# A change to a kernel

A Trainium2 kernel in raw Bass. Each change is traced through the code before it is run; then its result is given, and at the end why.

## The inputs

From the reference program:

~~~python
D_MODEL = 1024
BATCH = 1
SEQ = 256
DEPTH = 2
DEC_BATCH = 8
DEC_SEQ = 4
PAST_LEN = 1024
PAGE_SIZE = 128
N_EVEN = (DEPTH + 1) // 2
N_ODD = DEPTH // 2
HEAD_DIM = 64
N_Q_HEADS = 8
N_KV_HEADS = 2
Q_PER_KV = N_Q_HEADS // N_KV_HEADS
ROT_DIM = HEAD_DIM // 4
ROPE_THETA = 500000.0
N_IDX_HEADS = 4
IDX_DIM = 64
TOPK_MAX = 256
Q_BLOCK = 128
ATTN_DIM = N_Q_HEADS * HEAD_DIM
KV_DIM = N_KV_HEADS * HEAD_DIM
CONV_DIM = D_MODEL // 2
CONV_W = 3
IN_EVEN_SIZES = (ATTN_DIM, KV_DIM, KV_DIM, N_IDX_HEADS * IDX_DIM, IDX_DIM, N_IDX_HEADS, CONV_DIM, CONV_DIM, CONV_DIM)
IN_EVEN_DIM = sum(IN_EVEN_SIZES)
IN_EVEN_SPLITS = tuple(int(c) for c in np.cumsum(IN_EVEN_SIZES)[:-1])
OUT_EVEN_DIM = ATTN_DIM + CONV_DIM
RWKV_HEAD = 64
RWKV_HEADS = D_MODEL // RWKV_HEAD
LORA_W = 64
LORA_A = 64
LORA_G = 128
GN_EPS = 64e-5
D_FF = 2816
N_EXPERTS = 8
TOP_K_EXPERTS = 2
RMS_EPS = 1e-6
kernel_name = 'dsa_shortconv_rwkv7_moe_step'
~~~

The reference program's inputs, by name, type and shape:

~~~text
x_prompt: float32 [1, 256, 1024]
x_sample: float32 [8, 4, 1024]
cache_k: float32 [1, 80, 128, 2, 64]
cache_v: float32 [1, 80, 128, 2, 64]
cache_idx_k: float32 [1, 80, 128, 64]
state_conv: float32 [1, 8, 2, 512]
state_shift: float32 [1, 8, 1024]
state_wkv: float32 [1, 8, 16, 64, 64]
page_table: int32 [8, 8]
norm_mix_even: float32 [1, 1024]
w_in_even: float32 [1, 1024, 2628]
conv_w: float32 [1, 3, 512]
w_out_even: float32 [1, 1024, 1024]
norm_ffn_even: float32 [1, 1024]
ffn_gate: float32 [1, 1024, 2816]
ffn_up: float32 [1, 1024, 2816]
ffn_down: float32 [1, 2816, 1024]
norm_mix_odd: float32 [1, 1024]
rwkv_mu: float32 [1, 6, 1024]
rwkv_w_rkv: float32 [1, 3, 1024, 1024]
rwkv_w0: float32 [1, 1024]
rwkv_w1: float32 [1, 1024, 64]
rwkv_w2: float32 [1, 64, 1024]
rwkv_a0: float32 [1, 1024]
rwkv_a1: float32 [1, 1024, 64]
rwkv_a2: float32 [1, 64, 1024]
rwkv_g1: float32 [1, 1024, 128]
rwkv_g2: float32 [1, 128, 1024]
rwkv_k_k: float32 [1, 1024]
rwkv_k_a: float32 [1, 1024]
rwkv_r_k: float32 [1, 16, 64]
rwkv_ln_w: float32 [1, 1024]
rwkv_ln_b: float32 [1, 1024]
rwkv_w_o: float32 [1, 1024, 1024]
norm_ffn_odd: float32 [1, 1024]
moe_router: float32 [1, 1024, 8]
moe_gate: float32 [1, 8, 1024, 2816]
moe_up: float32 [1, 8, 1024, 2816]
moe_down: float32 [1, 8, 2816, 1024]
norm_final: float32 [1024]
~~~

## The kernel

This version passes the check below. Parts that the changes do not touch are left out, as marked.

~~~python
from contextlib import ExitStack
import numpy as np
import concourse.bass as bass
from concourse import mybir
F32 = mybir.dt.float32
I32 = mybir.dt.int32
U32 = mybir.dt.uint32
ALU = mybir.AluOpType
ACT = mybir.ActivationFunctionType
AX = mybir.AxisListType
P = 128
D = 1024
KC = D // P
TP = 256
NB, TS = 8, 4
NS = NB * TS
T = TP + NS
TILES = ((0, 128), (128, 128), (256, NS))
HD = 64
# ... lines 20 to 26 left out
NE = 8
RH = 16
POOL_ROWS = 48
CH = 64
# ... lines 31 to 33 left out
GN_EPS = 64e-5
# ... lines 35 to 38 left out
RING = 11
SLOT = 1024
SBUF_END = 229344
FH = FF // 2
# ... lines 43 to 46 left out
Q0, K0, V0, IQ0, IK0, IW0, CB0, CC0, CH0 = 0, 512, 640, 768, 1024, 1088, 1092, 1604, 2116
VEC_NAMES = ["norm_mix_even", "norm_ffn_even", "norm_mix_odd", "norm_ffn_odd", "mu", "rwkv_w0", "rwkv_a0",
             "rwkv_k_k", "rwkv_k_a", "rwkv_r_k", "rwkv_ln_w"]
VEC = {}
_at = 0
for _n in VEC_NAMES:
    VEC[_n] = _at
# ... lines 54 to 76 left out
        for half in (0, 8):
# ... lines 78 to 127 left out
        self.items = []
    def add(self, name, pieces, freed_by, value):
        self.items.append((name, pieces, freed_by, value))
def build(nc, I, O):
    ctx = ExitStack()
    place = [16512]
    def sbt(name, shape, dtype=F32, at=None):
        n = int(np.prod(shape[1:])) * 4
        n = (n + 31) // 32 * 32
        if at is None:
            at = place[0]
            place[0] += n
        assert at + n <= 229344, (name, at + n)
        t = nc.alloc_sbuf_tensor_at(name, list(shape), dtype, offset=at)
        ends[name] = at + n
        starts[name] = at
        return t
    ends, starts = {}, {}
    def sem(name):
        return ctx.enter_context(nc.semaphore(name))
    ring = [sbt(f"ring{i}", [P, SLOT]) for i in range(RING)]
    cst = sbt("cst", [P, NCOL])
    C = {k: cst[:, a:b] for k, (a, b) in COL.items()}
    vecT = sbt("vecT", [P, 2 * P + 64])
    xT = sbt("xT", [P, KC, T])
    ms = sbt("ms", [P, T])
    rs = sbt("rs", [P, T])
    arena = place[0]
    bk = [nc.alloc_psum_tensor(f"bk{i}", [P, 512], F32) for i in range(8)]
# ... lines 157 to 218 left out
    place[0] = arena
# ... lines 220 to 225 left out
    place[0] = arena
    gT = sbt("gT", [P, KC, T])
# ... lines 228 to 230 left out
    lwT = sbt("lwT", [P, KC, T])
# ... lines 232 to 234 left out
    vT = sbt("vT", [P, KC, T])
# ... lines 236 to 240 left out
    AR = sbt("AR", [P, KC, 2 * T], at=starts["xn2"])
# ... lines 242 to 251 left out
    Sp = sbt("Sp", [P, 2, KC, HD])
# ... lines 253 to 256 left out
    gst = sbt("gst", [P, 3, RH])
    gst2 = sbt("gst2", [P, 3, RH])
    HEADS = [P, 2, 2, KC]
    L = sbt("L", HEADS + [CH], at=starts["t1"])
    Y = sbt("Y", HEADS + [CH], at=starts["cum"])
    X = sbt("X", HEADS + [CH], at=starts["aT"])
    M = sbt("M", HEADS + [CH], at=starts["mx"])
    Cj = [sbt(f"Cj{i}", HEADS + [CH], at=starts[n]) for i, n in enumerate(("lwT", "cumx"))]
    GK = sbt("GK", HEADS + [P], at=starts["rT"])
    AW = sbt("AW", HEADS + [P], at=starts["lwT"])
    BG = sbt("BG", HEADS + [P], at=starts["mx"])
    TU = sbt("TU", HEADS + [P], at=starts["BK"])
    Vt = sbt("Vt", HEADS + [CH], at=starts["aT"])
    Kt = sbt("Kt", HEADS + [CH], at=starts["t1"])
    FT = sbt("FT", [P, NCH - 1, KC, P], at=starts["lwT"])
# ... lines 272 to 277 stand in the diff
    Sn = sbt("Sn", [P, NB // 2, RH * HD], at=starts["ring0"] + 16384)
    BKm = sbt("BKm", [P, KC, NB, HD], at=starts["ring0"] + 16384)
# ... lines 280 to 287 left out
    WY = sbt("WY", [P, KC, HD], at=small + 8192)
    Zs = sbt("Zs", [P, KC, HD], at=small + 10240)
# ... lines 290 to 296 stand in the diff
    pick = sbt("pick", [P, 3, CAP], at=starts["xn3"] + 8448 + 2 * 4224)
    y_out = sbt("y_out", [P, 3, D], at=starts["xn3"])
# ... lines 299 to 309 left out
    sel = sbt("sel", [P, 3, NE])
    comb = sbt("comb", [P, 3, NE])
    gates = sbt("gates", [P, 3, 2])
    NIT = NE * (T // CAP)
    rank = sbt("rank", [P, 3, NIT])
    share = sbt("share", [P, 3, NIT])
    blocks_f = sbt("blocks_f", [1, 4])
    blocks = sbt("blocks", [1, 1], I32)
    ssf = sbt("ssf", [P, 3])
# ... lines 319 to 331 left out
    slot_in = [sem(f"slot_in{i}") for i in range(RING)]
    out_done = sem("out_done")
    dve_chain, pool_chain = sem("dve_chain"), sem("pool_chain")
# ... lines 335 to 338 left out
    sq_ok, ssq_mm, ms_ok, sd_ok, xn_ok = sem("sq_ok"), sem("ssq_mm"), sem("ms_ok"), sem("sd_ok"), sem("xn_ok")
# ... lines 340 to 343 left out
    turn_mm, turn_ok = sem("turn_mm"), sem("turn_ok")
# ... lines 345 to 357 left out
    om_mm, om_ok = sem("om_mm"), sem("om_ok")
# ... lines 359 to 365 left out
    d_mm, d_act, d_dve, s_ok = (sem(n) for n in ("delta_mm", "delta_act", "delta_dve", "state_ok"))
# ... lines 367 to 374 stand in the diff
    up_mm, hp_ok = sem("up_mm"), sem("hp_ok")
    ye_ok, sc_mm, sc_ok, piece_use = (sem(n) for n in ("ye_ok", "sc_mm", "sc_ok", "piece_use"))
    fin_ok = sem("fin_ok")
    plan = Plan()
# ... lines 379 to 381 left out
    def add_cols(name, w, cols, freed_by, value):
        n = sum(c for _, c in cols)
        pieces, at = [], 0
        for c0, c in cols:
            def dst(s, at=at, c=c, n=n):
# ... lines 387 to 391 left out
    IN_JOBS = [("ik", [(IK0, 64), (IK0, 64)]), ("iq0", [(IQ0, 128)]), ("iq1", [(IQ0 + 128, 128)]), ("k", [(K0, 128)])]
# ... lines 393 to 416 left out
    for q in range(FC // 2):
        for w in (gate0, up0):
            for half in range(2):
                src = w[512 * half:512 * half + 512, 256 * q:256 * q + 256].rearrange("(k p) n -> p k n", p=P)
                plan.add(f"gu{q}", [(slot4, src)], gu_mm, 2 * q + 2)
    for half in range(2):
# ... lines 423 to 435 left out
    landed, _sum = [], [0] * RING
# ... lines 437 to 445 left out
    for ph in PHASES:
        USES_AT.append(USES_AT[-1] + (NM if ph.startswith("down") else KC) - 1)
    USES_E = USES_AT[-1]
    def piece_free(n):
        e, ph, i = n // (6 * KC), n // KC % 6, n % KC
# ... lines 451 to 454 left out
        half = int(name[-1])
# ... lines 456 to 463 left out
        def link(ins):
            count[0] += 1
            ins.then_inc(s, 1)
            eng.wait_ge(s, count[0])
        return link
    mm = nc.tensor.matmul
    def half_(i):
        return slice(HD * i, HD * i + HD)
# ... lines 472 to 481 left out
    def banked(i):
        return bk[i][:].rearrange("p (h t) -> p h t", h=KC)
    def banked4(i):
        return bk[i][:].rearrange("p (h t) -> p h t", h=4)
    GRP = ((0, 1), (2, 3), (4, 5))
    DELTA = ["V0", "V1", "b0", "b1", "b2", "b3", "G00", "G01", "G10", "G11", "A0", "A1", "W0", "W1", "B0", "B1", "K0", "K1",
             "R0", "R1", "T00", "T01", "T10", "T11", "F0", "F1", "F3", "D01", "D23", "y0", "y1", "c1", "c2", "c3"]
    bank_of = {n: GRP[(20 + i) % 3] for i, n in enumerate(DELTA)}
# ... lines 490 to 496 stand in the diff
                     "T00", "T01", "T10", "T11", "F0", "F1", "F3", "D01", "c1", "c2", "c3"])
# ... lines 498 to 504 stand in the diff
            eng.wait_ge(d_act, da_at[name])
        if name in dd_at:
            eng.wait_ge(d_dve, dd_at[name])
    def turned_s(eng, name):
        if name in sa_at:
            eng.wait_ge(sm_act, sa_at[name])
        if name in sd_at:
            eng.wait_ge(sm_dve, sd_at[name])
    def rms_act(act, n, src, square):
        for c in range(KC):
            nc.scalar.activation(square[:, c], src[:, c], ACT.Square).then_inc(sq_ok, 1)
        act.wait_ge(ms_ok, n + 1)
        nc.scalar.activation(rs[:], ms[:], ACT.Sqrt).then_inc(sd_ok, 1)
    def rms_pe(pe, n, square, bank=0):
# ... lines 519 to 522 left out
    def rms_factor(dve, link, n, bank=0):
# ... lines 524 to 527 left out
    def rms_dve(dve, link, n, src, gain, dst):
        rms_factor(dve, link, n)
        for c in range(KC):
            nc.vector.scalar_tensor_tensor(dst[:, c], src[:, c], vecT[:, gain + c:gain + c + 1], rs[:],
                                           ALU.mult, ALU.mult).then_inc(xn_ok, 1)
# ... lines 533 to 536 left out
    def paged(pool, dst, b, table, landed):
        pool.indirect_dma_start(dst[:, b].rearrange("p u d -> p (u d)"), None, page_rows(table),
                                bass.IndirectOffsetOnAxis(ap=pg_row[:, b:b + 1], axis=0)).then_inc(landed, 16)
    @block.sync
    def _(sp):
        HEAD_COLS = COL["row16"][1]
        sp.dma_start(cst[:, 0:HEAD_COLS], I["consts"][:, 0:HEAD_COLS]).then_inc(ident_in, 16)
        sp.dma_start(x_rows[0:NS, 2, :], I["x_sample"].rearrange("b t d -> (b t) d")).then_inc(x_in, 16)
# ... lines 545 to 548 left out
        sp.dma_start(cst[:, HEAD_COLS:], I["consts"][:, HEAD_COLS:]).then_inc(cst_in, 16)
        sp.dma_start(pair_c[:], I["pairings"]).then_inc(cst_in, 16)
        for n, (name, pieces, freed_by, value) in enumerate(plan.items):
# ... lines 552 to 571 stand in the diff
        def piece_load(n):
            e, ph, i = n // (6 * KC) % NE, n // KC % 6, n % KC
            name, half = PHASES[ph], int(PHASES[ph][-1])
            if name.startswith("down"):
                src = I["moe_down"][0, e][half * FH:(half + 1) * FH, :].rearrange("(p m) d -> p (m d)", p=P)
                src = src[:, FH * i:FH * (i + 1)]
            else:
                w = I["moe_gate" if name.startswith("gate") else "moe_up"][0, e]
                src = w[P * i:P * (i + 1), half * FH:(half + 1) * FH]
            sp.dma_start(parts[ph % 3][:, FH * i:FH * (i + 1)], src).then_inc(piece_in(ph % 3, i)[0], 16)
# ... lines 582 to 587 stand in the diff
            for n in range(AHEAD, 6 * KC * NE + AHEAD):
                if n < 3 * KC:
                    sp.wait_ge(down_mm, blk * (2 * NE) + FC)
                else:
                    done, first, per, value = piece_free(n - 3 * KC)
                    sp.wait_ge(done, blk * per + (first + value))
                piece_load(n)
        for n in range(KC):
            i, q = n // 4, n % 4
            sp.wait_ge(fin_ok, i + 1)
            landed_, base, step = piece_in(i, 2 * q)
            sp.wait_ge(landed_, n_blocks * (2 * NE * step) + (base + step))
# ... lines 600 to 605 left out
    def _(pe):
        def project(pe, weights_n, rhs, out):
            w = weights(pe, weights_n)[:, :].rearrange("p (k n) -> p k n", k=KC)
            for k in range(KC):
                last = mm(out, w[:, k], rhs[:, k], start=k == 0, stop=k == KC - 1)
            return last
        pe.wait_ge(ident_in, 16)
        pe.wait_ge(vec_in, 16)
        nc.tensor.transpose(bk[0][:, 0:P], vec_rows[:, 0, :], C["ident"])
        nc.tensor.transpose(bk[0][:, P:P + 84], vec_rows[0:84, 1, :], C["ident"][0:84, 0:84])
# ... lines 616 to 666 left out
                last = nc.tensor.transpose(bk[(0, 5)[half]][:, m * P:(m + 1) * P], k_pages[:, b, 4 * half + m], C["ident"])
# ... lines 668 to 697 left out
        for i, (t0, tn) in enumerate(TILES):
# ... lines 699 to 707 left out
        for i, (t0, tn) in enumerate(TILES):
# ... lines 709 to 762 left out
        for i, (t0, tn) in enumerate(TILES):
            for m, part in enumerate((rp[:, RK], raw[:, 8], rp[:, RIK])):
                last = nc.tensor.transpose(bk[1 + i][0:tn, m * P:(m + 1) * P], part[:, t0:t0 + tn], C["ident"])
# ... lines 766 to 818 left out
        n0 = len(IN_JOBS) + 1
# ... lines 820 to 828 left out
        def spread(g):
            if g == 0:
                pe.wait_ge(sel_ok, 2)
            else:
                pe.wait_ge(att_ok, 1)
            mm(bk[0][:, SEL_S:SEL_S + TS], C["sel_spread"][:, g * P:(g + 1) * P], sel_new[:], start=True, stop=True)
            for s in (1, 2, 3, 0):
                last = mm(bk[s][:, 0:SEL_S], C["sel_spread"][NS * s:NS * s + NS, g * P:(g + 1) * P],
                          sc4[NS * s:NS * s + NS, 0:SEL_S], start=True, stop=True)
            last.then_inc(spread_mm, 1)
# ... lines 839 to 847 left out
                last = nc.tensor.transpose(bk[o][0:w_, at:at + P], att_s[:, g, n * P:n * P + w_], C["ident"])
# ... lines 849 to 876 left out
            last = nc.tensor.transpose(bk[4][0:2 + 2 * NB, c * P:(c + 1) * P], u_last[:, c], C["ident"])
# ... lines 878 to 881 left out
            last = nc.tensor.transpose(bk[2][:, P * g:P * g + P], o_rows[:, g], C["ident"])
# ... lines 883 to 893 left out
            last = nc.tensor.transpose(bk[0][:, P * a:P * a + P], os_rows[:, a], C["ident"])
# ... lines 895 to 911 left out
        for half in range(2):
# ... lines 913 to 943 left out
            last = nc.tensor.transpose(bk[(5, 0)[c // 4]][0:1 + NB, (c % 4) * P:(c % 4 + 1) * P], e_last[:, c], C["ident"])
# ... lines 945 to 1019 left out
                last = nc.tensor.transpose(bk[(x, y)[hp // 4]][:, (hp % 4) * P:(hp % 4 + 1) * P], src(hp), C["ident"])
# ... lines 1021 to 1042 left out
        for hp in range(KC):
# ... lines 1044 to 1080 left out
        for ph in range(2):
# ... lines 1082 to 1093 left out
        for i, (name, before) in enumerate((("B0", "A1"), ("B1", "W0"), ("K0", "W1"), ("K1", "B0"))):
# ... lines 1095 to 1112 left out
                    last = nc.tensor.transpose(bk[6 + hp % 2][:, b2 * P:(b2 + 1) * P], Sn[:, b2, P * hp:P * hp + P], C["ident"])
# ... lines 1114 to 1130 left out
        for half in range(2):
# ... lines 1132 to 1141 left out
        for hp in range(KC):
# ... lines 1143 to 1147 left out
        for n, name in enumerate(("D01", "D23")):
# ... lines 1149 to 1158 left out
            last.then_inc(d_mm, 1)
            if n == 0:
                turned_s(pe, "S3")
                for hp in range(KC):
                    for b in range(NB):
                        for par in range(2):
                            new = lambda x: x.rearrange("p (a t) -> p a t", a=2)[:, :, TS * b:TS * b + TS]
                            last = mm(new(bk[6 + par][half_(par), hp * 2 * NS:(hp + 1) * 2 * NS]),
# ... lines 1167 to 1175 stand in the diff
                        for cc in range(2):
                            par, r = cc ^ ph, half_(cc)
# ... lines 1178 to 1182 left out
        def chain(c, part):
            x = bank_of[f"c{c}"]
            for i in range(4):
                for par in range(2):
                    hp = 4 * (par ^ part) + i
                    last = mm(bk[x[par ^ part]][half_(par), i * CH:(i + 1) * CH], FT[half_(par), c - 1, hp, 0:CH],
                              Sp[half_(par), (c - 1) % 2, hp], start=True, stop=True)
            return last
        def from_state(c):
            p2, r = c // 2, half_(c % 2)
            for hp in range(KC):
                for par in range(2):
                    last = mm(bk[bank_of[f"y{p2}"][par]][r, hp * CH:(hp + 1) * CH], FT[half_(par), c - 1, hp, CH:P],
                              Sp[half_(par), (c - 1) % 2, hp], start=False, stop=True, skip_group_check=True)
# ... lines 1197 to 1268 stand in the diff
            for k in range(KC):
                last = mm(bk[1][0:tn, NE * i:NE * i + NE], xn3[:, k, t0:t0 + tn], w_rt[:, k], start=k == 0, stop=k == KC - 1)
        last.then_inc(lg_mm, 1)
        for m in range(12):
            src, i, half = (xn3, xT)[m // 6], m // 2 % 3, m % 2
            t0, tn = TILES[i]
# ... lines 1275 to 1293 stand in the diff
                for i in range(3):
                    last = mm(gate_bk[c // 4][:, (c % 4) * CAP:(c % 4 + 1) * CAP], xr[:, i, c * P:(c + 1) * P],
                              pick[:, i], start=i == 0, stop=i == 2)
            last.then_inc(xe_mm, 1)
        def scatter(blk, e, g):
# ... lines 1299 to 1304 left out
            t0, tn = TILES[i]
# ... lines 1306 to 1342 left out
        def expert(blk, e):
# ... lines 1344 to 1371 left out
            for i, (t0, tn) in enumerate(TILES):
                last = nc.tensor.transpose(gate_bk[2][0:CAP, t0:t0 + tn], give[0:tn, i], C["ident"][0:tn, 0:tn])
            last.then_inc(gt_mm, 1)
# ... lines 1375 to 1381 stand in the diff
            for e in range(NE):
# ... lines 1383 to 1386 left out
    def _(act):
        act.wait_ge(small_dve, done_at["ones"])
# ... lines 1389 to 1391 left out
        for c in range(KC):
            act.wait_ge(xT_mm, c + 1)
            nc.scalar.copy(xT[:, c], bk[1 + c % 4][:, 0:T]).then_inc(xT_ok, 1)
        act.wait_ge(small_dve, done_at["ones"])
        act.wait_ge(xT_mm, KC)
        for i, (t0, tn) in enumerate(TILES):
# ... lines 1398 to 1432 left out
        for i, (t0, tn) in enumerate(TILES):
# ... lines 1434 to 1441 left out
        for i, (t0, tn) in enumerate(TILES):
# ... lines 1443 to 1455 left out
        for name, m, w_ in (("k", 0, P), ("v", 1, P), ("idx_k", 2, HD)):
# ... lines 1457 to 1588 left out
        for par in range(2):
# ... lines 1590 to 1597 left out
        for i, name in enumerate(("B0", "B1", "K0", "K1")):
            act.wait_ge(d_mm, d_at[name])
            dst = (BG[:, i % 2, :, 0:4, 0:CH], Kt[:, i % 2, :, 0:4])[i // 2]
# ... lines 1601 to 1626 left out
        for par in range(2):
            last = nc.scalar.copy(WY[half_(par), 0:4], banked4(6)[0:2 * NS, :, HD * par:HD * par + HD])
        last.then_inc(sm_act, 1)
        def out_rows(p2):
# ... lines 1631 to 1633 left out
            last.then_inc(d_act, 1)
        act.wait_ge(d_mm, d_at["y0"])
        out_rows(0)
        act.wait_ge(sm_mm, sm_at["U"])
        for par in range(2):
            r = slice(HD * par, HD * par + NS)
            last = nc.scalar.copy(Zs[r], banked(6 + par)[r])
# ... lines 1641 to 1674 stand in the diff
            for i in range(2):
                last = nc.scalar.copy(xe[:, 4 * i:4 * i + 4].rearrange("p k c -> p (k c)"), gate_bk[i][:, 0:4 * CAP])
# ... lines 1677 to 1700 left out
        for i, (t0, tn) in enumerate(TILES):
# ... lines 1702 to 1706 left out
    def _(dve):
        link = chained(dve, dve_chain)
        V = nc.vector
# ... lines 1710 to 1727 left out
            last = V.tensor_scalar(diag[:, i], C["ident"], rstd[:, i:i + 1], None, ALU.mult)
# ... lines 1729 to 1903 left out
        for half in range(2):
# ... lines 1905 to 2007 left out
        for par in range(2):
# ... lines 2009 to 2013 left out
        V.tensor_tensor(Ys[:], Ys[:], per_head(C["ident64"][:, 0:NS]), ALU.add).then_inc(sm_dve, 1)
# ... lines 2015 to 2035 left out
        for par in range(2):
# ... lines 2037 to 2060 left out
            V.tensor_tensor(FT[:, c - 1, h, 0:CH], banked4(i)[:, :, 0:CH], per_head(C["ident64"], 4), ALU.add)
            return V.tensor_tensor(FT[:, c - 1, h, CH:P], banked4(i)[:, :, CH:P], AR[:, h, TP + CH * c:TP + CH * c + CH], ALU.add)
        for half in range(2):
# ... lines 2064 to 2072 left out
        V.tensor_tensor(Sp[:, 0], banked(bank_of["D01"][0]), decay(0), ALU.mult).then_inc(s_ok, 1)
        dve.wait_ge(s_ok, 1)
        V.tensor_copy(gst[0:1, 2, 0:1], Sp[0:1, 0, 0, 0:1]).then_inc(d_dve, 1)
        dve.wait_ge(sm_mm, sm_at["E"])
        V.tensor_copy(W2v[HD:P], banked(7)[HD:P]).then_inc(sm_dve, 1)
        dve.wait_ge(sm_mm, sm_at["F"])
        for par in range(2):
            last = V.tensor_copy(WY[half_(par), 4:8], banked4(7)[0:2 * NS, :, HD * par:HD * par + HD])
        last.then_inc(sm_dve, 1)
        def next_state(c):
            dve.wait_ge(d_mm, d_at[f"c{c}"])
            turned(dve, ("D01", "D23", "D23")[c - 1])
            for i in range(2):
                last = V.tensor_tensor(D1[:, c, 4 * i:4 * i + 4], bk[bank_of[f"c{c}"][i]][:, 0:4 * HD].rearrange(
                    "p (h v) -> p h v", h=4), D1[:, c, 4 * i:4 * i + 4], ALU.add)
# ... lines 2088 to 2151 stand in the diff
            link(V.tensor_copy(lg[r, i], bk[1][r, NE * i:NE * i + NE]))
            link(V.max(top_v[r, i], lg[r, i]))
# ... lines 2154 to 2161 left out
        V.tensor_copy(blocks_f[0:1, 0:1], gates[0:1, 0, 1:2]).then_inc(gx_ok, 1)
        dve.wait_ge(gx_ok, 2)
        for i, (t0, tn) in enumerate(TILES):
# ... lines 2165 to 2168 left out
            link(V.tensor_scalar(comb[r, i], hot1[r, i], gates[r, i, 0:1], None, ALU.mult))
            link(V.scalar_tensor_tensor(comb[r, i], hot2[r, i], gates[r, i, 1:2], comb[r, i], ALU.mult, ALU.add))
# ... lines 2171 to 2183 stand in the diff
            link(V.tensor_tensor(blocks_f[0:1, 1:2], blocks_f[0:1, 1:2], blocks_f[0:1, 2:3], ALU.add))
        V.tensor_copy(blocks[:], blocks_f[0:1, 1:2]).then_inc(blocks_ok, 1)
# ... lines 2186 to 2246 left out
        for i, (t0, tn) in enumerate(TILES):
# ... lines 2248 to 2250 left out
    def _(pool):
        link = chained(pool, pool_chain)
        G = nc.gpsimd
# ... lines 2254 to 2322 left out
        G_ = nc.gpsimd
# ... lines 2324 to 2356 left out
        pool.wait_ge(sm_mm, sm_at["L"])
# ... lines 2358 to 2362 left out
        pool.wait_ge(sm_mm, sm_at["S3"])
        pool.wait_ge(sm_act, sa_at["B"])
        for hp in range(KC):
            G_.tensor_tensor(BKm[:, hp], BKs[:, hp].unsqueeze(1).broadcast_to([P, NB, HD]),
                             C["sample_row"].unsqueeze(2).broadcast_to([P, NB, HD]), ALU.mult).then_inc(sm_pool, 1)
        pool.wait_ge(sm_mm, sm_at["E"])
# ... lines 2369 to 2374 stand in the diff
          "rwkv_g2", "rwkv_w_o", "moe_router", "moe_gate", "moe_up", "moe_down", "norm_final"]
OUTPUTS = [("y_prompt", (1, TP, D)), ("y_sample", (NB, TS, D)), ("k_prompt", (1, 1, TP, NKV, HD)),
# ... lines 2377 to 2391 left out
def kernel(**inputs):
# ... lines 2393 to 2395 left out
    arrays, I, O = {}, {}, {}
    for name, a in laid_out(inputs).items():
        arrays[f"in_{name}"] = a
        I[name] = nc.dram_tensor(f"in_{name}", a.shape, mybir.dt.from_np(a.dtype), kind="ExternalInput").ap()
    for name, shape in OUTPUTS:
        O[name] = nc.dram_tensor(f"out_{name}", shape, F32, kind="ExternalOutput").ap()
# ... lines 2402 to 2404 left out
~~~

## The check

Each version is built for the chip and then run in the instruction-level simulator with its race detector on. The run must end, and the outputs must be finite and agree with the reference within bounds. A version can fail by a data race, a semaphore race, a deadlock, NaN or inf, wrong values, a read of memory that it has not written, or a refusal by the build. The simulator fills memory that was never written with NaN and refuses most reads of bytes that still belong to an earlier tile. The race detector takes semaphore waits and drains, with what follows from them, as order. Queue order serves between TensorE's matmuls and transposes, except in the row-tile case below; on another engine it does not order a compute instruction's write after an earlier compute instruction's read, whatever the distance. It also counts as data races, when nothing orders them, two engines on one PSUM bank and 32-partition quadrant, reads included; two matmuls from different row tiles of one tiling mode into one bank and quadrant; and two Pool instructions in which different Q7 cores both read or both write the same 16 partitions, the cores being counted from each operand's start partition. A wait on an engine's compute instruction covers its earlier compute instructions. Most reads of SBUF or PSUM bytes last written under another tensor's name are refused, padding included.

## Change 1, to the kernel above

~~~diff
--- before.py
+++ after.py
@@ -272,6 +272,12 @@
     D1 = sbt("D1", [P, NCH, KC, HD], at=starts["cum"])
     y_rows = sbt("y_rows", [P, 3, D], at=starts["mx"])
     gsq = sbt("gsq", [P, 3, D], at=starts["BK"])
+    y_s = y_rows[:, 2, 0:4 * HD]
+    gsq_s = gsq[:, 2, 0:4 * HD]
+    z = sbt("z", [P, 3, T], at=starts["lwT"])
+    RO_AT = [starts["AR"] + 4 * SLOT * i for i in range(2)] + [starts["GK"] + 4 * SLOT * i for i in range(4)] + \
+        [starts["Vt"] + 4 * SLOT * i for i in range(2)]
+    ro = [sbt(f"ro{c}", [P, SLOT], at=RO_AT[c]) for c in range(KC)]
     st_rows = sbt("st_rows", [HD, RH, HD], at=starts["t1"])
     small = starts["ring0"] + 2 * 16384
     Ss = sbt("Ss", [P, KC, NB * HD], at=starts["ring0"])
@@ -290,7 +296,8 @@
     assert small + 12288 <= starts["ring0"] + RING * 4 * SLOT
     place[0] = arena
     xn3 = sbt("xn3", [P, KC, T])
-    sq3 = sbt("sq3", [P, KC, T])
+    place[0] += 4 * KC * T
+    sq3 = sbt("sq3", [P, KC, T], at=starts["lwT"])
     hidT = sbt("hidT", [P, 2, 3, FQ], at=starts["xn3"])
     hp = sbt("hp", [P, 3, FQ], at=starts["xn3"] + 8448)
     sg2 = sbt("sg2", [P, 3, FQ], at=starts["xn3"] + 8448 + 4224)
@@ -367,8 +374,7 @@
     sm_mm, sm_act, sm_dve, sm_pool = (sem(n) for n in ("sample_mm", "sample_act", "sample_dve", "sample_pool"))
     sn_in, ws_out = sem("sn_in"), sem("ws_out")
     st_out, s6_in = sem("pieces3"), sem("pieces2")
-    gn_ok, gn_act, yT_mm, oT_ok = (sem(n) for n in ("gn_ok", "gn_act", "yT_mm", "oT_ok"))
-    gns_ok, gnq_ok = sem("gns_ok"), sem("gnq_ok")
+    gn_dve, gn_act, gn_pool, yT_mm, oT_ok, oT_pool = (sem(n) for n in ("gn_dve", "gn_act", "gn_pool", "yT_mm", "oT_ok", "oT_pool"))
     tk_mm, tk_ok, lg_mm, gx_ok, sel2_ok = (sem(n) for n in ("tk_mm", "tk_ok", "lg_mm", "gx_ok", "sel2_ok"))
     rt_in, rank_mm, blocks_ok = sem("rt_in"), sem("rank_mm"), sem("blocks_ok")
     pick_ok, xe_mm, xe_ok, gt_mm, gt_ok = (sem(n) for n in ("pick_ok", "xe_mm", "xe_ok", "gt_mm", "gt_ok"))
@@ -490,7 +496,7 @@
     bank_of["c2"] = bank_of["c3"] = bank_of["c1"]
     counted = lambda names: {n: i + 1 for i, n in enumerate(names)}
     d_at = counted(["V0", "V1", "b0", "b1", "b2", "b3", "G00", "G01", "G10", "G11", "A0", "A1", "W0", "W1", "B0", "B1", "K0",
-                    "K1", "R0", "R1", "T00", "T01", "T10", "T11", "F0", "F1", "F3", "D01", "D23", "c1", "y0", "c2", "c3", "y1"])
+                    "K1", "R0", "R1", "T00", "T01", "T10", "T11", "F0", "F1", "F3", "D01", "D23", "c1", "c2", "y0", "y1", "c3"])
     da_at = counted(["V0", "V1", "A0", "A1", "W0", "W1", "B0", "B1", "K0", "K1", "T00", "T01", "T10", "T11", "D01", "D23",
                      "y0", "y1"])
     dd_at = counted(["b0", "b1", "b2", "b3", "G00", "G01", "G10", "G11", "A0", "A1", "B0", "B1", "K0", "K1", "R0", "R1",
@@ -498,7 +504,15 @@
     sm_at = counted(["V", "G", "L", "M", "Y", "B", "S0", "S1", "S2", "S3", "E", "F", "H", "U", "y"] +
                     [f"K{h}" for h in range(KC)])
     sa_at = counted(["V", "M", "B", "S0", "S1", "S2", "S3", "E", "F", "U"] + [f"K{h}" for h in range(KC)])
-    sd_at = counted(["G", "L", "Y", "S0", "S1", "S2", "S3", "E", "F", "H", "y"] + [f"K{h}" for h in range(KC)])
+    sd_at = counted(["G", "L", "Y", "S0", "S1", "S2", "S3", "E", "F", "H", "y"])
+    K_BANKS = [(6, 7)] * 4 + [(4, 5), (6, 7)] * 2
+    gd_at = counted(["m0", "m2", "c2", "m1", "c1", "v0", "v2", "r0", "v1", "r2", "n2", "r1", "n1", "cleared"])
+    ga_at = counted(["q0", "q2", "q1", "s0", "s2", "s1", "z2", "z5", "z7"])
+    gp_at = counted(["vb", "c0", "n0"])
+    ON_POOL = (2, 5, 7)
+    oT_at = {c: (oT_pool, ON_POOL.index(c) + 1) if c in ON_POOL else
+             (oT_ok, [k for k in range(KC) if k not in ON_POOL].index(c) + 1) for c in range(KC)}
+    yT_bank = lambda c: 2 + c % 6
     sp_at = counted(["Z", "hat"] + [f"m{h}" for h in range(KC)] + [f"d{h}" for h in range(KC)])
     def turned(eng, name):
         if name in da_at:
@@ -552,20 +566,26 @@
             if n >= RING:
                 old = plan.items[n - RING]
                 sp.wait_ge(old[2], old[3])
-            if n == len(plan.items) - KC:
+            c = n - (len(plan.items) - KC)
+            if c == 0:
                 sp.wait_ge(job_mm, NIN + 48)
                 for b in range(NB):
                     sp.dma_start(Sn[half_(b % 2), b // 2].rearrange("p (h k) -> p h k", h=RH),
                                  I["state_wkv"][0, b].rearrange("h v k -> v h k")).then_inc(sn_in, 16)
-                for hp in range(KC):
-                    turned_s(sp, f"K{hp}")
-                    for par in range(2):
-                        sp.dma_start(O["wkv_sample"][0, :, 2 * hp + par].rearrange("b v k -> v b k"),
-                                     Ss[half_(par), hp].rearrange("p (b k) -> p b k", b=NB)).then_inc(ws_out, 16)
-                sp.wait_ge(ws_out, 16 * RH)
+                sp.wait_ge(sm_mm, sm_at["E"])
+                turned(sp, "F3")
+            if c == 2:
+                sp.wait_ge(d_mm, d_at["y0"])
             for view, src in pieces:
-                sp.dma_start(view(ring[n % RING]), src).then_inc(slot_in[n % RING], 16)
-        sp.wait_ge(oT_ok, KC)
+                sp.dma_start(view(ring[n % RING] if c < 0 else ro[c]), src).then_inc(slot_in[n % RING], 16)
+        def new_state(hp):
+            turned_s(sp, f"K{hp}")
+            for par in range(2):
+                sp.dma_start(O["wkv_sample"][0, :, 2 * hp + par].rearrange("b v k -> v b k"),
+                             Ss[half_(par), hp].rearrange("p (b k) -> p b k", b=NB)).then_inc(ws_out, 16)
+        for hp in range(2):
+            new_state(hp)
+        sp.wait_ge(om_mm, KC + 2)
         sp.wait_ge(out_done, 16 * (OUT_1 + 1))
         sp.dma_start(w_rt[:], I["moe_router"][0].rearrange("(k p) e -> p k e", p=P)).then_inc(rt_in, 16)
         sp.dma_start(gain_f[:], I["norm_final"].partition_broadcast(P)).then_inc(rt_in, 16)
@@ -582,6 +602,9 @@
         AHEAD = 2 * KC
         for n in range(AHEAD):
             piece_load(n)
+        for hp in range(2, KC):
+            new_state(hp)
+        sp.wait_ge(ws_out, 16 * RH)
         sp.wait_ge(blocks_ok, 1)
         n_blocks = sp.value_load(blocks[0:1, 0:1], min_val=1, max_val=T // CAP)
         with sp.Fori(0, n_blocks) as blk:
@@ -1167,9 +1190,7 @@
                                       Ss[half_(par), hp, HD * b:HD * b + HD], new(AR[half_(par), hp, 2 * TP:2 * T]),
                                       start=True, stop=True)
                 last.then_inc(sm_mm, 1)
-        turned(pe, "F3")
-        turned(pe, "D01")
-        for ph in range(2):
+        def products(ph):
             for p2 in range(2):
                 for hp in range(KC):
                     for term in range(2):
@@ -1197,72 +1218,101 @@
             return last
         turned_s(pe, "E")
         turn_s(W2v, 2 * NS).then_inc(sm_mm, 1)
+        turned(pe, "F3")
+        turned(pe, "D01")
+        products(0)
         turned(pe, "D23")
         pe.wait_ge(s_ok, 1)
         chain(1, 0)
+        chain(1, 1).then_inc(d_mm, 1)
+        products(1)
         turned_s(pe, "F")
         for hp in range(KC):
             for par in range(2):
                 last = mm(bk[6 + par][HD * par:HD * par + NS, hp * HD:(hp + 1) * HD], Gs[half_(par), hp, 0:NS],
                           Zs[half_(par), hp], start=True, stop=True)
         last.then_inc(sm_mm, 1)
-        chain(1, 1).then_inc(d_mm, 1)
-        from_state(1).then_inc(d_mm, 1)
         pe.wait_ge(s_ok, 2)
         chain(2, 0)
+        chain(2, 1).then_inc(d_mm, 1)
         turned_s(pe, "H")
         for hp in range(KC):
             for par in range(2):
                 r = slice(HD * par, HD * par + NS)
                 last = mm(bk[6 + par][r, hp * HD:(hp + 1) * HD], Ys[r, hp], Ws[r, hp], start=True, stop=True)
         last.then_inc(sm_mm, 1)
-        chain(2, 1).then_inc(d_mm, 1)
+        from_state(1).then_inc(d_mm, 1)
         from_state(2)
-        pe.wait_ge(s_ok, 3)
-        chain(3, 0)
         turned_s(pe, "U")
         for hp in range(KC):
             for par in range(2):
                 last = mm(bk[6 + par][half_(par), hp * HD:(hp + 1) * HD], Gs[half_(par), hp], Zs[half_(par), hp],
                           start=True, stop=True)
         last.then_inc(sm_mm, 1)
+        pe.wait_ge(s_ok, 3)
+        from_state(3).then_inc(d_mm, 1)
+        chain(3, 0)
         chain(3, 1).then_inc(d_mm, 1)
-        from_state(3).then_inc(d_mm, 1)
-        for hp in range(KC):
-            turned_s(pe, f"K{hp - 1}" if hp else "y")
+        def new_state(hp):
             pe.wait_ge(sm_pool, sp_at[f"d{hp}"])
             for b in range(NB):
                 for par in range(2):
                     r = half_(par)
-                    mm(bk[6 + par][r, b * HD:(b + 1) * HD], Ss[r, hp, HD * b:HD * b + HD], C["ident64"][r],
+                    mm(bk[K_BANKS[hp][par]][r, b * HD:(b + 1) * HD], Ss[r, hp, HD * b:HD * b + HD], C["ident64"][r],
                        start=b == 0, stop=False, skip_group_check=True)
             for par in range(2):
                 r = half_(par)
-                last = mm(bk[6 + par][r, :], Zs[r, hp], BKm[r, hp].rearrange("p b k -> p (b k)"),
+                last = mm(bk[K_BANKS[hp][par]][r, :], Zs[r, hp], BKm[r, hp].rearrange("p b k -> p (b k)"),
                           start=False, stop=True, skip_group_check=True)
             last.then_inc(sm_mm, 1)
-        pe.wait_ge(s_ok, 4)
-        turned(pe, "c3")
-        for hp in range(KC):
-            last = nc.tensor.transpose(bk[bank_of["c3"][hp // 4]][0:HD, (hp % 4) * P:(hp % 4 + 1) * P], Sp[:, 1, hp], C["ident"])
-        last.then_inc(turn_mm, 1)
-        pe.wait_ge(gn_ok, 3)
-        pe.wait_ge(turn_ok, 4)
+        turned_s(pe, "y")
+        new_state(0)
+        turned_s(pe, "K0")
+        new_state(1)
+        def turn_y(c, i):
+            t0, tn = TILES[i]
+            if i < 2:
+                return nc.tensor.transpose(bk[yT_bank(c)][:, t0:t0 + tn], y_rows[:, i, c * P:(c + 1) * P], C["ident"])
+            r = slice(NS * (c // 2), NS * (c // 2) + NS)
+            return nc.tensor.transpose(bk[yT_bank(c)][:, t0:t0 + tn], y_s[r, P * (c % 2):P * (c % 2) + P], C["ident"][r, r])
+        pe.wait_ge(gn_pool, gp_at["n0"])
+        pe.wait_ge(gn_dve, gd_at["n2"])
+        for c in range(4):
+            turn_y(c, 0)
+            turn_y(c, 2)
+        pe.wait_ge(gn_dve, gd_at["n1"])
         for c in range(KC):
             if c >= 4:
-                pe.wait_ge(oT_ok, c - 3)
-            for i, (t0, tn) in enumerate(TILES):
-                last = nc.tensor.transpose(bk[2 + c % 4][:, t0:t0 + tn], y_rows[0:tn, i, c * P:(c + 1) * P],
-                                           C["ident"][0:tn, 0:tn])
-            last.then_inc(yT_mm, 1)
-        pe.wait_ge(oT_ok, KC)
+                if c < 6:
+                    turned_s(pe, "K1")
+                else:
+                    pe.wait_ge(*oT_at[c - 6])
+                turn_y(c, 0)
+                turn_y(c, 2)
+            turn_y(c, 1).then_inc(yT_mm, 1)
         for c in range(KC):
             if c >= 4:
                 pe.wait_ge(om_ok, KC + c - 3)
-            project(pe, n0 + c, gT, bk[2 + c % 4][:, 0:T]).then_inc(om_mm, 1)
+            pe.wait_ge(slot_in[(n0 + c) % RING], landed[n0 + c])
+            w = ro[c][:, :].rearrange("p (k n) -> p k n", k=KC)
+            for k in range(KC):
+                if c == 0:
+                    pe.wait_ge(*oT_at[k])
+                last = mm(bk[2 + c % 4][:, 0:T], w[:, k], gT[:, k], start=k == 0, stop=k == KC - 1)
+            last.then_inc(om_mm, 1)
+            if c == 1:
+                pe.wait_ge(s_ok, 4)
+                turned(pe, "c3")
+                for hp in range(KC):
+                    last = nc.tensor.transpose(bk[bank_of["c3"][hp // 4]][0:HD, (hp % 4) * P:(hp % 4 + 1) * P],
+                                               Sp[:, 1, hp], C["ident"])
+                last.then_inc(turn_mm, 1)
         n0 += KC
         pe.wait_ge(om_ok, KC + KC)
+        pe.wait_ge(turn_ok, 4)
         rms_pe(pe, 2, sq3)
+        turned_s(pe, "K1")
+        new_state(2)
         pe.wait_ge(xn_ok, 3 * KC)
         pe.wait_ge(rt_in, 32)
         for i, (t0, tn) in enumerate(TILES):
@@ -1275,19 +1325,26 @@
             if m >= 4:
                 pe.wait_ge(tk_ok, m - 3)
             for c in range(4):
-                last = nc.tensor.transpose(bk[4 + m % 4][0:tn, c * P:(c + 1) * P], src[:, 4 * half + c, t0:t0 + tn],
+                last = nc.tensor.transpose(bk[2 + m % 4][0:tn, c * P:(c + 1) * P], src[:, 4 * half + c, t0:t0 + tn],
                                            C["ident"])
             last.then_inc(tk_mm, 1)
         pe.wait_ge(sel2_ok, 1)
         for i, (t0, tn) in enumerate(TILES):
             for j in range(i + 1):
                 jn = TILES[j][1]
-                last = mm(bk[2][0:tn, NE * i:NE * i + NE], C["before" if j == i else "ones"][0:jn, 0:tn], sel[0:jn, j],
+                last = mm(bk[0][0:tn, NE * i:NE * i + NE], C["before" if j == i else "ones"][0:jn, 0:tn], sel[0:jn, j],
                           start=j == 0, stop=j == i)
         for j in range(3):
             jn = TILES[j][1]
-            last = mm(bk[2][0:1, 4 * NE:5 * NE], C["ones"][0:jn, 0:1], sel[0:jn, j], start=j == 0, stop=j == 2)
+            last = mm(bk[0][0:1, 4 * NE:5 * NE], C["ones"][0:jn, 0:1], sel[0:jn, j], start=j == 0, stop=j == 2)
         last.then_inc(rank_mm, 1)
+        pe.wait_ge(tk_ok, 12)
+        turned_s(pe, "K2")
+        new_state(3)
+        new_state(4)
+        for hp in range(5, KC):
+            turned_s(pe, f"K{hp - 2}")
+            new_state(hp)
         gate_bk, up_bk, down_bk = bk[0:3], bk[3:6], bk[6:8]
         def gather():
             for c in range(KC):
@@ -1375,7 +1432,7 @@
             narrow(blk, e, 5, 1)
         pe.wait_ge(blocks_ok, 1)
         n_blocks = pe.value_load(blocks[0:1, 0:1], min_val=1, max_val=T // CAP)
-        pe.wait_ge(tk_ok, 12)
+        turned_s(pe, "K7")
         with pe.Fori(0, n_blocks) as blk:
             pe.wait_ge(pick_ok, blk * (NE + 1) + 1)
             gather()
@@ -1641,34 +1698,56 @@
         last.then_inc(sm_act, 1)
         act.wait_ge(d_mm, d_at["y1"])
         out_rows(1)
-        for hp in range(KC):
+        def square(i, ready, value):
+            act.wait_ge(ready, value)
+            src, dst = (y_s, gsq_s) if i == 2 else (y_rows[:, i], gsq[:, i])
+            nc.scalar.activation(dst, src, ACT.Square).then_inc(gn_act, 1)
+        def root(i):
+            act.wait_ge(gn_dve, gd_at[f"v{i}"])
+            n = 4 if i == 2 else RH
+            nc.scalar.activation(gst2[:, i, 0:n], gst2[:, i, 0:n], ACT.Sqrt).then_inc(gn_act, 1)
+        def new_state(hp):
             act.wait_ge(sm_mm, sm_at[f"K{hp}"])
-            nc.scalar.copy(Ss[0:HD, hp], bk[6][0:HD, :]).then_inc(sm_act, 1)
+            for par in range(2):
+                last = nc.scalar.copy(Ss[half_(par), hp], bk[K_BANKS[hp][par]][half_(par), :])
+            last.then_inc(sm_act, 1)
+        square(0, gn_pool, gp_at["c0"])
+        square(2, gn_dve, gd_at["c2"])
+        square(1, gn_dve, gd_at["c1"])
+        new_state(0)
+        root(0)
+        root(2)
+        root(1)
+        new_state(1)
+        for j, c in enumerate(ON_POOL):
+            act.wait_ge(yT_mm, c + 1)
+            w_ = VEC["rwkv_ln_w"] + c
+            nc.scalar.activation(z[:, j], bk[yT_bank(c)][:, 0:T], ACT.Copy, scale=vecT[:, w_:w_ + 1]).then_inc(gn_act, 1)
         act.wait_ge(turn_mm, 4)
         for i in range(2):
             last = nc.scalar.copy(st_rows[:, 8 * i:8 * i + 8].rearrange("p h k -> p (h k)"), bk[bank_of["c3"][i]][0:HD, :])
         last.then_inc(turn_ok, 1)
         act.wait_ge(turn_ok, 4)
         act.dma_start(O["wkv_prompt"][0, 0].rearrange("h v k -> v h k"), st_rows[:]).then_inc(out_done, 16)
-        for i, (t0, tn) in enumerate(TILES):
-            act.wait_ge(gn_act, i + 1)
-            nc.scalar.activation(gsq[0:tn, i], y_rows[0:tn, i], ACT.Square).then_inc(gnq_ok, 1)
-        act.wait_ge(gns_ok, 2)
-        nc.scalar.activation(gst2[:, 0:2], gst2[:, 0:2], ACT.Sqrt).then_inc(gnq_ok, 1)
-        act.wait_ge(gns_ok, 3)
-        nc.scalar.activation(gst2[0:NS, 2], gst2[0:NS, 2], ACT.Sqrt).then_inc(gnq_ok, 1)
-        act.wait_ge(om_ok, KC + KC)
+        for c in range(KC):
+            act.wait_ge(om_ok, KC + c + 1)
+            nc.scalar.activation(sq3[:, c], xT[:, c], ACT.Square).then_inc(sq_ok, 1)
+        act.wait_ge(ms_ok, 3)
+        nc.scalar.activation(rs[:], ms[:], ACT.Sqrt).then_inc(sd_ok, 1)
+        new_state(2)
         act.wait_ge(out_done, 16 * (OUT_1 + 1))
-        rms_act(act, 2, xT, sq3)
+        act.wait_ge(gn_dve, gd_at["cleared"])
         for m in range(12):
             dst, i, half = (xr, acc)[m // 6], m // 2 % 3, m % 2
             tn = TILES[i][1]
             act.wait_ge(tk_mm, m + 1)
-            nc.scalar.copy(dst[0:tn, i, 512 * half:512 * half + 512], bk[4 + m % 4][0:tn, :]).then_inc(tk_ok, 1)
+            nc.scalar.copy(dst[0:tn, i, 512 * half:512 * half + 512], bk[2 + m % 4][0:tn, :]).then_inc(tk_ok, 1)
         act.wait_ge(gx_ok, 1)
         for i, (t0, tn) in enumerate(TILES):
             last = nc.scalar.activation(gates[0:tn, i, 1:2], gates[0:tn, i, 1:2], ACT.Exp)
         last.then_inc(gx_ok, 1)
+        for hp in range(3, KC):
+            new_state(hp)
         gate_bk, down_bk = bk[0:3], bk[6:8]
         def rows_in(blk, e):
             act.wait_ge(xe_mm, blk * NE + e + 1)
@@ -2088,64 +2167,81 @@
             last.then_inc(d_dve, 1)
             dve.wait_ge(d_dve, dd_at[f"c{c}"])
             if c >= 2:
-                dve.wait_ge(d_mm, d_at[("y0", "c2")[c - 2]])
+                dve.wait_ge(d_mm, d_at[("y0", "y0")[c - 2]])
             V.tensor_tensor(Sp[:, c % 2], D1[:, c], decay(c), ALU.mult).then_inc(s_ok, 1)
+        per_value = lambda x: x.unsqueeze(2).broadcast_to([P, x.shape[1], HD])
+        gn_rows = [y_rows[:, 0].rearrange("p (h v) -> p h v", v=HD), y_rows[:, 1].rearrange("p (h v) -> p h v", v=HD),
+                   y_s.rearrange("p (h v) -> p h v", v=HD)]
+        gn_sq = [gsq[:, 0].rearrange("p (h v) -> p h v", v=HD), gsq[:, 1].rearrange("p (h v) -> p h v", v=HD),
+                 gsq_s.rearrange("p (h v) -> p h v", v=HD)]
+        gn_of = lambda x, i: x[:, i, 0:4 if i == 2 else RH]
+        def mean(i):
+            link(V.tensor_reduce(gn_of(gst, i), gn_rows[i], AX.X, ALU.add))
+            V.tensor_scalar(gn_of(gst, i), gn_of(gst, i), 1.0 / HD, None, ALU.mult).then_inc(gn_dve, 1)
+        def centre(i):
+            dve.wait_ge(gn_dve, gd_at[f"m{i}"])
+            V.tensor_tensor(gn_rows[i], gn_rows[i], per_value(gn_of(gst, i)), ALU.subtract).then_inc(gn_dve, 1)
+        def variance(i):
+            dve.wait_ge(gn_act, ga_at[f"q{i}"])
+            link(V.tensor_reduce(gn_of(gst2, i), gn_sq[i], AX.X, ALU.add))
+            V.tensor_scalar(gn_of(gst2, i), gn_of(gst2, i), 1.0 / HD, GN_EPS, ALU.mult, ALU.add).then_inc(gn_dve, 1)
+        def inverse(i):
+            dve.wait_ge(gn_act, ga_at[f"s{i}"])
+            V.reciprocal(gn_of(gst2, i), gn_of(gst2, i)).then_inc(gn_dve, 1)
+        def scaled(i):
+            dve.wait_ge(gn_dve, gd_at[f"r{i}"])
+            V.tensor_tensor(gn_rows[i], gn_rows[i], per_value(gn_of(gst2, i)), ALU.mult).then_inc(gn_dve, 1)
+        next_state(1)
         dve.wait_ge(sm_mm, sm_at["H"])
         for par in range(2):
             r = slice(HD * par, HD * par + NS)
             last = V.tensor_tensor(Ws[r], banked(6 + par)[r], WY[r], ALU.add)
         last.then_inc(sm_dve, 1)
-        next_state(1)
         next_state(2)
+        dve.wait_ge(d_act, da_at["y0"])
+        mean(0)
         dve.wait_ge(sm_mm, sm_at["y"])
+        by_head = y_s.rearrange("p (h a v) -> p h a v", h=2, a=2)
         for par in range(2):
             r = slice(HD * par + NS, HD * par + 2 * NS)
-            last = V.tensor_tensor(y_rows[0:NS, 2].rearrange("p (h a v) -> p h a v", h=KC, a=2)[:, :, par],
-                                   banked(6 + par)[r], WY[r], ALU.add)
+            for q in range(4):
+                last = V.tensor_tensor(by_head[NS * q:NS * q + NS, :, par], banked(6 + par)[r, 2 * q:2 * q + 2],
+                                       WY[r, 2 * q:2 * q + 2], ALU.add)
         last.then_inc(sm_dve, 1)
+        dve.wait_ge(sm_dve, sd_at["y"])
+        mean(2)
+        centre(2)
+        dve.wait_ge(d_act, da_at["y1"])
+        mean(1)
+        centre(1)
+        variance(0)
+        variance(2)
+        inverse(0)
+        variance(1)
+        inverse(2)
+        scaled(2)
+        inverse(1)
+        scaled(1)
+        dve.wait_ge(gn_pool, gp_at["vb"])
+        for c in range(KC):
+            if c in ON_POOL:
+                continue
+            dve.wait_ge(yT_mm, c + 1)
+            w_ = VEC["rwkv_ln_w"] + c
+            link(V.scalar_tensor_tensor(vT[:, c], bk[yT_bank(c)][:, 0:T], vecT[:, w_:w_ + 1], vT[:, c],
+                                        ALU.mult, ALU.add))
+            V.tensor_tensor(gT[:, c], vT[:, c], gT[:, c], ALU.mult).then_inc(oT_ok, 1)
         next_state(3)
-        for pair in range(KC):
-            dve.wait_ge(sm_mm, sm_at[f"K{pair}"])
-            V.tensor_copy(Ss[HD:P, pair], bk[7][HD:P, :]).then_inc(sm_dve, 1)
-        heads = lambda x, tn, i: x[0:tn, i].rearrange("p (h v) -> p h v", h=RH)
-        spread = lambda x, tn, i: x[0:tn, i].unsqueeze(2).broadcast_to([tn, RH, HD])
-        for i, (t0, tn) in enumerate(TILES):
-            if i < 2:
-                dve.wait_ge(d_act, da_at[f"y{i}"])
-            else:
-                dve.wait_ge(sm_dve, sd_at["y"])
-            y_ = heads(y_rows, tn, i)
-            link(V.tensor_reduce(gst[0:tn, i], y_, AX.X, ALU.add))
-            link(V.tensor_scalar(gst[0:tn, i], gst[0:tn, i], 1.0 / HD, None, ALU.mult))
-            V.tensor_tensor(y_, y_, spread(gst, tn, i), ALU.subtract).then_inc(gn_act, 1)
-        for i, (t0, tn) in enumerate(TILES):
-            dve.wait_ge(gnq_ok, i + 1)
-            link(V.tensor_reduce(gst2[0:tn, i], heads(gsq, tn, i), AX.X, ALU.add))
-            V.tensor_scalar(gst2[0:tn, i], gst2[0:tn, i], 1.0 / HD, GN_EPS, ALU.mult, ALU.add).then_inc(gns_ok, 1)
-        dve.wait_ge(gnq_ok, 4)
-        link(V.reciprocal(gst2[:, 0:2], gst2[:, 0:2]))
-        dve.wait_ge(gnq_ok, 5)
-        link(V.reciprocal(gst2[0:NS, 2], gst2[0:NS, 2]))
-        dve.wait_ge(gn_act, 3)
-        for i, (t0, tn) in enumerate(TILES):
-            V.tensor_tensor(heads(y_rows, tn, i), heads(y_rows, tn, i), spread(gst2, tn, i),
-                            ALU.mult).then_inc(gn_ok, 1)
-        for c in range(KC):
-            dve.wait_ge(yT_mm, c + 1)
-            w_, b_ = VEC["rwkv_ln_w"] + c, VEC["rwkv_ln_b"] + c
-            link(V.scalar_tensor_tensor(vT[:, c], bk[2 + c % 4][:, 0:T], vecT[:, w_:w_ + 1], vT[:, c],
-                                        ALU.mult, ALU.add))
-            V.scalar_tensor_tensor(gT[:, c], vT[:, c], vecT[:, b_:b_ + 1], gT[:, c],
-                                   ALU.add, ALU.mult).then_inc(oT_ok, 1)
         for c in range(KC):
             dve.wait_ge(om_mm, KC + c + 1)
             V.tensor_tensor(xT[:, c], xT[:, c], bk[2 + c % 4][:, 0:T], ALU.add).then_inc(om_ok, 1)
+        dve.wait_ge(om_ok, KC + KC)
+        rms_dve(dve, link, 2, xT, VEC["norm_ffn_odd"], xn3)
         V.memset(xr[:, 2], 0.0)
         V.memset(rank[:], -1.0)
         V.memset(share[:], 0.0)
-        link(V.memset(ssf[:], 1.0))
-        dve.wait_ge(om_ok, KC + KC)
-        rms_dve(dve, link, 2, xT, VEC["norm_ffn_odd"], xn3)
+        V.memset(ssf[:], 1.0).then_inc(gn_dve, 1)
+        dve.wait_ge(gn_dve, gd_at["cleared"])
         dve.wait_ge(lg_mm, 1)
         for i, (t0, tn) in enumerate(TILES):
             r = slice(0, tn)
@@ -2171,13 +2267,13 @@
         dve.wait_ge(rank_mm, 1)
         for i, (t0, tn) in enumerate(TILES):
             r = slice(0, tn)
-            link(V.scalar_tensor_tensor(rank[r, i, 0:NE], bk[2][r, NE * i:NE * i + NE], 1.0, sel[r, i], ALU.add, ALU.mult))
+            link(V.scalar_tensor_tensor(rank[r, i, 0:NE], bk[0][r, NE * i:NE * i + NE], 1.0, sel[r, i], ALU.add, ALU.mult))
             link(V.tensor_scalar(rank[r, i, 0:NE], rank[r, i, 0:NE], -1.0, None, ALU.add))
             for b in range(T // CAP):
                 if b:
                     V.tensor_scalar(rank[r, i, NE * b:NE * b + NE], rank[r, i, 0:NE], -float(CAP * b), None, ALU.add)
                 link(V.tensor_copy(share[r, i, NE * b:NE * b + NE], comb[r, i]))
-        link(V.tensor_reduce(blocks_f[0:1, 0:1], bk[2][0:1, 4 * NE:5 * NE], AX.X, ALU.max))
+        link(V.tensor_reduce(blocks_f[0:1, 0:1], bk[0][0:1, 4 * NE:5 * NE], AX.X, ALU.max))
         link(V.tensor_scalar(blocks_f[0:1, 1:2], blocks_f[0:1, 0:1], float(CAP), 1.0, ALU.is_gt, ALU.add))
         for b in range(2, T // CAP):
             link(V.tensor_scalar(blocks_f[0:1, 2:3], blocks_f[0:1, 0:1], float(CAP * b), None, ALU.is_gt))
@@ -2369,6 +2465,21 @@
         for hp in range(KC):
             old = Ss[:, hp].rearrange("p (b v) -> p b v", b=NB)
             G_.tensor_tensor(old, old, PS[:, hp].unsqueeze(2).broadcast_to([P, NB, HD]), ALU.mult).then_inc(sm_pool, 1)
+        turned(pool, "b3")
+        for c in range(KC):
+            b_ = VEC["rwkv_ln_b"] + c
+            last = G_.tensor_scalar(vT[:, c], vT[:, c], vecT[:, b_:b_ + 1], None, ALU.add)
+        last.then_inc(gn_pool, 1)
+        y_0 = y_rows[:, 0].rearrange("p (h v) -> p h v", v=HD)
+        pool.wait_ge(gn_dve, gd_at["m0"])
+        G_.tensor_tensor(y_0, y_0, gst[:, 0].unsqueeze(2).broadcast_to([P, RH, HD]), ALU.subtract).then_inc(gn_pool, 1)
+        pool.wait_ge(gn_dve, gd_at["r0"])
+        pool.wait_ge(gn_pool, gp_at["c0"])
+        G_.tensor_tensor(y_0, y_0, gst2[:, 0].unsqueeze(2).broadcast_to([P, RH, HD]), ALU.mult).then_inc(gn_pool, 1)
+        for j, c in enumerate(ON_POOL):
+            pool.wait_ge(gn_act, ga_at[f"z{c}"])
+            link(G_.tensor_tensor(z[:, j], z[:, j], vT[:, c], ALU.add))
+            G_.tensor_tensor(gT[:, c], z[:, j], gT[:, c], ALU.mult).then_inc(oT_pool, 1)
     ctx.close()
 INPUTS = ["x_prompt", "x_sample", "cache_k", "cache_v", "cache_idx_k", "state_wkv", "w_in_even", "w_out_even",
           "ffn_gate", "ffn_up", "ffn_down", "rwkv_w_rkv", "rwkv_w1", "rwkv_w2", "rwkv_a1", "rwkv_a2", "rwkv_g1",
~~~

### Trace

1. The hunks, in order.
- Tensors: adds `y_s`, `gsq_s` (128 partitions × 256 columns of `y_rows`/`gsq`), `z` at `lwT`, `ro0..7` over AR, GK and Vt; moves `sq3` to `lwT`.
- Semaphores: `gn_dve`, `gn_pool`, `oT_pool` replace `gn_ok`, `gns_ok`, `gnq_ok`; `d_at` is reordered; tables `gd_at`, `ga_at`, `gp_at`, `oT_at`, `K_BANKS`, `yT_bank` are added.
- SP: the last KC weights go to `ro[c]`; state stores are split around the piece loads.
- PE: `products` is split, chain/from_state reordered, new-state steps spread out, the y transposes use banks 2..7, token rows use banks 2..5, ranks use bank 0.
- ACT, DVE, Pool: the norm is shared among the three, and Pool finishes chunks 2, 5, 7.

2. Do the counting tables match the increments? DVE issues m0, m2, c2, m1, c1, v0, v2, r0, v1, r2, n2, r1, n1, cleared, which is `gd_at`. ACT issues q0, q2, q1, s0, s2, s1, z2, z5, z7, which is `ga_at`. Pool issues vb, c0, n0. `oT_at` gives chunks 0, 1, 3, 4, 6 the `oT_ok` values 1..5, and chunks 2, 5, 7 the `oT_pool` values 1..3. PE increments `d_mm` as c1, c2, y0, y1, c3, matching `d_at`. All agree.

3. Delta banks. In `DELTA`, F3 is index 26: (20+26)%3=1, banks (2,3). D01 gives (4,5), D23 (0,1), y0 (2,3), y1 (4,5), c1 (0,1), and c2, c3 copy c1. `products(0)` follows `turned(pe, "F3")` and `turned(pe, "D01")`, so both output pairs are free. `chain(1, 0)` follows `turned(pe, "D23")`. `chain(2, 0)` waits `s_ok` 2 and `chain(3, 0)` waits `s_ok` 3, each after DVE has read banks 0 and 1.

4. Is a state overwritten early? `next_state(2)` writes `Sp[:, 0]`, which `from_state(1)` reads; it waits for y0, incremented by `from_state(1)`. `next_state(3)` writes `Sp[:, 1]` and first waits d_mm c3, the last of that sequence, after `from_state(2)` and `chain(2)`. Closed by those two waits.

5. `y_s` layout. For q=0..3, DVE writes partitions 32q..32q+31 with pairs 2q, 2q+1, both parities: 128×256 elements, all written. `turn_y(c, 2)` reads partitions 32*(c//2) and columns 128*(c%2), so c=5 reads q=2, second pair: pair 5. Operand starts 0, 32, 64, 96 are row-tile positions that the Trainium skill allows for TensorE.

6. Norm hazards. Pool's c0 waits m0, whose DVE work waited `da_at["y0"]`. Pool's n0 overwrites `y_rows[:, 0]` after r0, and r0 follows s0, v0 and q0, so ACT's square read is finished. Scaled(2) and scaled(1) have the same chain. `vb` waits b3 before Pool changes `vT`; DVE waits `gp_at["vb"]` before using it.

7. Overlays. GK, Vt, AW, BG and TU serve the same delta step; their full placement is left out. `ro2..7` wait d_mm y0, which PE increments after both `products` calls. `ro0`, `ro1` wait E and F3, after the printed AR reads by the sample products and FT. Lines 1178 to 1182 hide the operands of `products`, so AR use there is not seen. `z` lands on FT only after yT_mm 3, past `from_state(3)` and `chain(3, 1)`. `sq3` follows om_ok, which follows Pool's last z read through the `oT_at` waits. Parts placement is left out, so the KC + 2 wait cannot be measured fully.

8. The y transposes by hand. `yT_bank = lambda c: 2 + c % 6`: c=0..5 use banks 2..7, c=6 uses bank 2 again, c=7 bank 3 again. At c=4 and c=5 PE waits `turned_s(pe, "K1")`, so ACT has left banks 6 and 7. At c=6, `pe.wait_ge(*oT_at[0])` means DVE has read the old bank 2; at c=7, `oT_at[1]` does so for bank 3. Row tile 0 (c=0) and row tile 96 (c=6) in bank 2 are ordered by the same wait.

9. Output projection, same banks. `last = mm(bk[2 + c % 4][:, 0:T], w[:, k], gT[:, k], start=k == 0, ...)`. The first trip, c=0, writes bank 2. Is the c=6 transpose in bank 2 already read? The only oT wait before k=0 is `if c == 0: pe.wait_ge(*oT_at[k])` with k=0, that is `oT_ok` ≥ 1, which step 8 already met at c=6. The reader of chunk 6 is DVE's `V.scalar_tensor_tensor(vT[:, c], bk[yT_bank(c)][:, 0:T], ...)` with c=6, bank 2, columns 0:288; its completion is `oT_ok` = 5.

10. Could another wait cover it? The `slot_in` wait concerns the weight DMA. For k=1..5 the waits reach `oT_ok` 2, 3, 4 and `oT_pool` 1, 2. Only k=6 waits `oT_ok` 5. Thus k=0 overwrites chunk 6 in bank 2 and k=1..5 accumulate there, all without order against DVE's read. The `om_ok` guard starts at c=4. The removed `pe.wait_ge(oT_ok, KC)` before the projections was the line that covered this. The Trainium skill says that TensorE writing and VectorE reading one bank and quadrant at once is a collision, and neither queue orders the other.

11. Later c. For c=1, bank 3, k=7 of c=0 has waited `oT_pool` 3 and k=6 `oT_ok` 5, so chunk 7 and all others are read. Banks 4 and 5 (chunks 2, 3) are likewise covered. Only bank 2 is exposed.

12. Remaining waits. PE at c=1 waits `s_ok` 4: DVE reaches `next_state(3)` after its oT loop, and c3 was issued before. ACT's st_rows copy meets `turn_mm` and releases SP's `out_done`. K2 uses banks 6,7 after the projections; K4 and K6 use 4,5 after `tk_ok` 12 and `turned_s` K4. `rms_pe` on bank 0 follows `turn_ok` 4. The expert loop follows K7. No cycle appears.

13. Weighing. The missing order in step 9 exists on every schedule: PE's first projection matmul and DVE's chunk-6 read share all of bank 2's quadrants with no path between them. It is met at the output projection, before any wrong output could be compared. The unseen operands and placements are only possibilities. The forecast is a data race on PSUM bank 2, with corrupted chunk 6 as its consequence.

Verdict before the run: it fails with a data race (chance of passing: 4 in 100).

### Result

The version failed with a data race.

~~~text
PsumBankConflict: PSUM bank conflict (core 0): DVE READ(bk2) and the earlier PE WRITE(bk2) both use PSUM bank 2, partitions 0-31, and nothing orders them: the earlier instruction is PE instruction #3374 and engine DVE is only synchronized with PE instructions through #3368.
Prior Instruction I-6203 :  PE Matmult wait:S[oT_pool]>=1 out=[dt.float32@bk2_set:[[512, 128], [1, 288]]] in=[dt.float32@gT_129_set+576:[[2304, 128], [1, 288]], dt.float32@ro0_176_set+256:[[1024, 128], [1, 128]]] start_tensor_calc=False stop_tensor_calc=False tile_size=(128, 128) tile_position=(0, 0) 
Current Instruction I-14991 : DVE TensorScalarPtr wait:S[yT_mm]>=7 out=[dt.float32@vT_137_set+1728:[[2304, 128], [1, 288]]] in=[dt.float32@bk2_set:[[512, 128], [1, 288]], dt.float32@vecT_61_set+126:[[320, 128], [1, 1]], dt.float32@vT_137_set+1728:[[2304, 128], [1, 288]]] op0=AluOpType.mult reverse0=False op1=AluOpType.add reverse1=False apply_transpose=False is_tensor_scalar_addr=False is_scalar_tensor_tensor=True is_tensor_tensor_scan=False negate_second_output=False  update:S[dve_chain]++1
~~~

## Trying a fix

Steps 9 and 10 found this. I-6203 is the k=2 matmul (`gT`+576, `ro0`+256, `oT_pool`>=1); I-14991 reads chunk 6 (`vT`+1728, `yT_mm`>=7), both in `bk2`. The repair tried here supplies `oT_at[6]` before the first projection matmul.

~~~diff
--- before.py
+++ after.py
@@ -1291,4 +1291,5 @@
                 turn_y(c, 2)
             turn_y(c, 1).then_inc(yT_mm, 1)
+        pe.wait_ge(*oT_at[6])
         for c in range(KC):
             if c >= 4:
~~~

`oT_ok` at 5 follows DVE's linked read of chunk 6, so every projection matmul into bank 2 comes after it. Chunk 7 in bank 3 stays covered by k=7 of c=0. All eight `yT_mm` increments precede the wait, and DVE needs no projection for them, so no cycle or changed count arises. The remaining risk is a later fault, chiefly in the new overlays or piece loads, whose placement is left out. Chance of passing: 80 in 100.

The patched version passed the check.

The patched version passed; it was not run on a chip. The run bears out the missing order on bank 2 and shows no later fault in the overlays or piece loads. The patch cures the fault, since `oT_ok` 5 follows DVE's read of chunk 6. It gives up the overlap of the c = 0 projection's matmuls k = 0 to 5 with DVE's work through chunk 6. The same wait at `c == 0`, `k == 0` inside the loop would serve equally.

## Why change 1 failed

The deciding rule, from the Trainium skill's PSUM page and the checker's message, is that two engines must be ordered on one bank and quadrant. Before the change, `pe.wait_ge(oT_ok, KC)` ahead of all projections supplied that order. A chip would be harmed: a collision gives wrong reads, and k = 0 can overwrite unread data.

The trace in hindsight. Steps 9 and 10 decided it, and what they find holds.

One slip in step 9: "The only oT wait before k=0" is false for the queue as a whole. The transposes at c = 6 and c = 7 already wait `oT_at[0]` and `oT_at[1]`, so `oT_ok` had reached 2; chunk 6 needs 5, so the finding stands.

Step 7 rested partly on left-out operands and parts placement; the patched version keeps those overlays and passes, which settles them for the check. Step 12's absence of a cycle is likewise borne out by that pass.

To carry over. When one all-chunks wait is split into per-chunk waits inside the contraction loop, check for the first matmul that the previous reader of its output bank is awaited, as well as the operand that it reads.
